# A change to a kernel

A Trainium2 kernel in Tile for eight cores. Each change is traced through the code before it is run; then its result is given, and at the end why.

## The inputs

From the reference program:

~~~python
D_MODEL = 1024
BATCH = 1
SEQ = 1024
DEPTH = 1
CHUNK = 128
GM_GROUPS = 8
GM_WIDTH = 512
GM_GROUP_DIM = GM_WIDTH // GM_GROUPS
N_HEADS = 8
N_KV_HEADS = 2
HEAD_DIM = 64
Q_PER_KV = N_HEADS // N_KV_HEADS
Q_WIDTH = N_HEADS * HEAD_DIM
KV_WIDTH = N_KV_HEADS * HEAD_DIM
WINDOW = 128
BLOCK = 128
N_BRANCH = 2
D_FF = ((-(-8 * D_MODEL // 3) + 255) // 256) * 256
IN_WIDTH = 2 * GM_WIDTH + Q_WIDTH + 2 * KV_WIDTH + N_BRANCH * D_MODEL
N_MOD = 6
EPS = 1e-6
NEG_INF = -1e30
kernel_name = "hybrid_gmlp_swa_alibi_adaln_encoder"
_drawn_inputs = setup_float32
def setup_float32(seed: int = 0) -> dict:
    key = jax.random.key(0)
    ks = jax.random.split(key, 20)
    f32 = jnp.float32
    def nrm(k, shape, scale):
        return jax.random.normal(k, shape, f32) * scale
    def gain(k, shape):
        return 1.0 + 0.02 * jax.random.normal(k, shape, f32)
    L, D = DEPTH, D_MODEL
    return {
        "x": nrm(ks[0], (BATCH, SEQ, D), 1.0),
        "c": nrm(ks[1], (BATCH, D), 1.0),
        "w_ada": nrm(ks[2], (L, D, N_MOD * D), 0.5 * D ** -0.5),
        "b_ada": nrm(ks[3], (L, N_MOD * D), 0.02),
        "norm1_g": gain(ks[4], (L, D)),
        "w_in": nrm(ks[5], (L, D, IN_WIDTH), D ** -0.5),
        "gm_v_g": gain(ks[6], (L, GM_WIDTH)),
        "gm_w_s": nrm(ks[7], (L, GM_GROUPS, CHUNK, CHUNK), CHUNK ** -0.5),
        "gm_b_s": gain(ks[8], (L, GM_GROUPS, CHUNK)),
        "q_norm_g": gain(ks[9], (L, HEAD_DIM)),
        "k_norm_g": gain(ks[10], (L, HEAD_DIM)),
        "attn_sink": nrm(ks[11], (L, N_HEADS), 0.5),
        "w_a": nrm(ks[12], (L, GM_WIDTH, D), GM_WIDTH ** -0.5),
        "w_b": nrm(ks[13], (L, Q_WIDTH, D), Q_WIDTH ** -0.5),
        "w_o": nrm(ks[14], (L, D, D), D ** -0.5),
        "norm2_g": gain(ks[15], (L, D)),
        "w_ffn_in": nrm(ks[16], (L, D, 2 * D_FF), D ** -0.5),
        "w_ffn_out": nrm(ks[17], (L, D_FF, D), D_FF ** -0.5),
    }
def setup_float32(seed=0):
    import zlib
    import numpy as np
    out = dict(_drawn_inputs(seed))
    spreads = {}
    factors = {'b_ada': 2.792,
     'norm1_g': 8.0,
     'gm_v_g': 8.0,
     'gm_b_s': 8.0,
     'q_norm_g': 8.0,
     'k_norm_g': 8.0,
     'attn_sink': 8.0,
     'norm2_g': 8.0}
    for name, (base, spread) in spreads.items():
        noise = np.random.default_rng([zlib.crc32(name.encode()), seed]).standard_normal(out[name].shape)
        drawn = base * np.exp(spread * noise) if base else spread * noise
        out[name] = __import__('jax').numpy.asarray(drawn.astype(out[name].dtype))
    for name, factor in factors.items():
        out[name] = (out[name] * factor).astype(out[name].dtype)
    return out
def setup_inputs():
    return {k: jnp.asarray(v).astype(jnp.bfloat16) for k, v in setup_float32(0).items()}
~~~

## The kernel

This version passes the check below.

~~~python
import numpy as np
import ml_dtypes
import concourse.bass as bass
import concourse.tile as tile
from concourse import mybir
from concourse.masks import make_identity
from concourse.replica_groups import logical_to_physical_core_id as l2p
from concourse.libnrt import get_dma_mask_from_physical, CoreAddress
F32 = mybir.dt.float32
BF = mybir.dt.bfloat16
ALU = mybir.AluOpType
AF = mybir.ActivationFunctionType
ET = mybir.EngineType
MUL, ADD, MIN, POW = ALU.mult, ALU.add, ALU.min, ALU.pow
EPS = 1e-6
NFT = 11
PIECES = ((0, 0, 256), (0, 256, 256), (1, 0, 256), (1, 256, 256))
def input_shard_spec():
    return {
        "x": (None, ("core_a", "core_b"), None),
        "gm_v_g": (None, "hbm"),
        "gm_w_s": (None, "hbm", None, None),
        "gm_b_s": (None, "hbm", None),
        "attn_sink": (None, "hbm"),
        "w_a": (None, None, "hbm"),
        "w_b": (None, None, "hbm"),
        "w_o": (None, "hbm", None),
        "w_ffn_out": (None, "hbm", None),
    }
def route(arm, dst_rank):
    base = arm.logical - arm.logical % 8
    to = l2p(base + dst_rank, arm.node_id_4)
    a = CoreAddress.from_physical(to)
    return dict(pid=a.pnc, routing_id=a.rid, dma_engine_mask=get_dma_mask_from_physical(arm.pa.phys, to))
def bias_table():
    tab = np.zeros((8, 128, 768), np.float32)
    for b in range(8):
        p0 = b - b % 2
        sc = 1.0 if b % 2 == 0 else 1.0 / 16
        q = np.arange(128)[:, None]
        s = np.arange(128)[None, :]
        for i in range(2):
            for kk in range(3):
                kb, qb = p0 - 1 + i + kk, p0 + i
                dist = np.abs(kb * 128 + s - qb * 128 - q)
                ok = (dist <= 128) & (0 <= kb < 8)
                tab[b, :, i * 384 + kk * 128:i * 384 + kk * 128 + 128] = np.where(ok, dist * sc, 1e30)
    return tab.reshape(1024, 768).astype(ml_dtypes.bfloat16)
def kernel(tc, ins, outs):
    nc = tc.nc
    V, S, G, PE, SP = nc.vector, nc.scalar, nc.gpsimd, nc.tensor, nc.sync
    out = outs[0]
    tab = nc.inline_tensor(bias_table(), name="bias_base")
    loads = []
    def after(d, other):
        tc.add_manual_dep(d.ins, other.ins.name, mybir.DependencyInfo(mybir.DependencyClass.Sync, mybir.DependencyReason.DATA), reason="queue depth")
    def load(dst, src, depth=4, dep=None):
        d = SP.dma_start(out=dst, in_=src)
        if dep is not None:
            after(d, dep)
        elif depth and len(loads) >= depth:
            after(d, loads[-depth])
        loads.append(d)
        return d
    def small(dst, src):
        SP.dma_start(out=dst, in_=src)
    with tc.sbuf_pool(name="sb", bufs=1) as sb, tc.sbuf_pool(name="wk", bufs=2) as wk, \
            tc.psum_pool(name="ps", bufs=8) as pp, \
            tc.manual_schedule(engines={ET.PE, ET.DVE, ET.Activation, ET.Pool, ET.SP}):
        def T(name, shape, dt=BF, on=None):
            return sb.tile(shape, dt, name=name, tag=on or name)
        def bank(shape, dt=F32):
            return pp.tile(shape, dt, name="bank", tag="bank")
        cs = T("cs", [128, 8]); ada1 = T("ada1", [128, 8, 256]); ada2 = T("ada2", [128, 8, 512])
        b1 = T("b1", [2, 128]); b2 = T("b2", [4, 128])
        xs = T("xs", [128, 2, 1024])
        wqkv = T("wqkv", [128, 8, 384]); wv = T("wv", [128, 8, 256]); wu = T("wu", [128, 8, 256])
        wga = T("wga", [128, 8, 512]); wgb = T("wgb", [128, 8, 512])
        ws = T("ws", [128, 4, 128]); wsT = T("wsT", [128, 4, 128])
        base = T("base", [128, 768]); bias = T("bias", [128, 4, 768])
        wa = T("wa", [128, 4, 512]); wb = T("wb", [128, 4, 512]); wo = T("wo", [128, 4, 1024])
        wfi = [T(f"wfi{c}", [128, 2, 8, 256]) for c in range(4)]
        wfos = []
        pack = T("pack", [8, 128]); pack2 = T("pack2", [10, 128]); sink = T("sink", [128, 4]); vgain = T("vgain", [128, 256])
        bsb = T("bsb", [128, 2, 128])
        rows1 = T("rows1", [16, 128]); rows2 = T("rows2", [32, 128])
        kv = T("kv", [128, 4, 192])
        svx = T("svx", [128, 2], F32); svr = T("svr", [128, 2], F32)
        ina = T("ina", [128, 2, 2, 128]); inb = T("inb", [128, 2, 2, 128])
        inar = T("inar", [128, 2, 2, 128]); inbr = T("inbr", [128, 2, 2, 128])
        prx = T("prx", [128, 2, 8, 128])
        erx = T("erx", [128, 2, 512])
        gat = [T(f"gat{q}", [128, 8, n]) for q, (blk, c0, n) in enumerate(PIECES)]
        xT = T("xT", [128, 2, 8, 128]); hT = T("hT", [128, 8, 256])
        S.dma_start(out=cs[:], in_=ins["c"][0, :].rearrange("(p k) -> p k", k=8))
        for i in (0, 1):
            S.dma_start(out=xs[:, i, :], in_=ins["x"][0, i * 128:i * 128 + 128, :])
        S.dma_start(out=pack[:], in_=ins["norm1_g"][0, :].rearrange("(k p) -> k p", p=128))
        pid = SP.partition_id()
        h = pid % 2
        wada = ins["w_ada"][0].rearrange("(p k) n -> p k n", k=8)
        for k in (0, 4):
            load(ada1[:, k:k + 4, :], wada[:, k:k + 4, bass.ds(pid * 256, 256)], depth=0)
        small(b1[:], ins["b_ada"][0, bass.ds(pid * 256, 256)].rearrange("(t f) -> t f", f=128))
        warm = T("warm", [128, 512])
        V.memset(warm[:], 0.0)
        ones = T("ones", [128, 1])
        V.memset(ones[:], 1.0)
        onesf = T("onesf", [128, 128], F32)
        V.memset(onesf[:], 1.0)
        nhalf = T("nhalf", [128, 12], F32)
        V.memset(nhalf[:], -0.5)
        idf = T("idf", [128, 128], F32); idb = T("idb", [128, 128])
        make_identity(nc, idf[:])
        V.tensor_copy(idb[:], idf[:])
        tiny = T("tiny", [128, 1], F32)
        S.activation(tiny[:], nhalf[:, 0:1], AF.Gelu_apprx_tanh)
        wt = bank([128, 512])
        def heat(n):
            for _ in range(n):
                PE.matmul(wt[:], warm[:, 0:128], warm[:], start=True, stop=True)
        heat(8)
        with tc.collective(replica_groups=[list(range(8))], sems=20,
                           shared_outs=[t[:] for t in (rows1, rows2, svr, inar, inbr, prx, erx, *gat)] + [kv[:, 0, :], kv[:, 3, :]]) as cc:
            sem = list(cc.sems)
            hp = G.partition_id() % 2
            nsem = [0]
            def newsem():
                nsem[0] += 1
                return sem[nsem[0] - 1]
            def p2p(*pairs):
                ss = [newsem() for _ in pairs]
                for arm in tc.SwitchCoreId([ET.Pool], n=128):
                    for (dst, src), s in zip(pairs, ss):
                        cc.remote_dma(dst, src, remote_sem=s, **route(arm, arm.logical % 8 ^ 1))
                for (dst, src), s in zip(pairs, ss):
                    cc.wait_inc(s, 16, acquire=[dst])
            def hops(arm, src_rank):
                return bin(get_dma_mask_from_physical(l2p(arm.logical - arm.logical % 8 + src_rank, arm.node_id_4), arm.pa.phys)).count("1")
            th = T("th", [128, 8], F32); thc = T("thc", [128, 8], F32); cb = T("cb", [128, 8])
            S.activation(th[:], cs[:], AF.Tanh, scale=0.5)
            V.tensor_scalar(thc[:], th[:], 0.5, 0.5, MUL, ADD)
            V.tensor_tensor(cb[:], thc[:], cs[:], MUL)
            xh = T("xh", [128, 2, 1024])
            ss = T("ssx", [128, 2, 2], F32); sm = T("smx", [128, 2], F32); rs = T("rsx", [128, 2], F32)
            for i in range(2):
                S.activation(xh[:, i, 0:512], xs[:, i, 0:512], AF.Square, accum_out=ss[:, i, 0:1])
                V.tensor_tensor_reduce(xh[:, i, 512:1024], xs[:, i, 512:1024], xs[:, i, 512:1024], 1.0, 0.0, MUL, ADD, accum_out=ss[:, i, 1:2])
            V.tensor_tensor(sm[:], ss[:, :, 0], ss[:, :, 1], ADD)
            V.tensor_scalar(sm[:], sm[:], 1.0 / 1024, EPS, MUL, ADD)
            G.tensor_tensor(rs[:], sm[:], nhalf[:, 0:2], POW)
            xr = [bank([128, 8, 128], BF) for _ in range(2)]
            for i in range(2):
                for k in range(8):
                    PE.transpose(xr[i][:, k, :], xs[:, i, k * 128:k * 128 + 128], idb[:])
            def gemv_mm(w, n):
                m = bank([128, n])
                for j in range(n):
                    for k in range(8):
                        PE.matmul(m[:, j:j + 1], w[:, k, j * 128:j * 128 + 128], cb[:, k:k + 1], start=k == 0, stop=k == 7)
                return m
            def gemv_t(m, n, name):
                ms = T("gm" + name, [128, n], F32)
                V.tensor_copy(ms[:], m[:])
                mr = bank([n, 128])
                PE.matmul(mr[:], ms[:], idf[:], start=True, stop=True)
                return mr
            def gemv_row(mr, n, b, name):
                row = T("row" + name, [n, 128])
                return row, V.tensor_tensor(row[:], mr[:], b[:], ADD)
            pk = bank([128, 8], BF)
            PE.transpose(pk[:], pack[:], idb[0:8, 0:8])
            vec = T("vec", [128, 8], F32)
            V.tensor_copy(vec[:], pk[:])
            row1, sent1 = gemv_row(gemv_t(gemv_mm(ada1, 2), 2, "1"), 2, b1, "1")
            inc = cc.remote_dma_broadcast_einops(rows1[:], row1[:], remote_sem=newsem(), repeat="R p f -> S (R p) f")
            cc.wait_inc(sem[0], inc, acquire=[rows1[:]])
            for i in range(2):
                V.tensor_scalar(xh[:, i, :], xs[:, i, :], rs[:, i:i + 1], None, MUL)
            w_in = ins["w_in"][0].rearrange("(k p) n -> p k n", p=128)
            load(wqkv[:, 0:4, 0:256], w_in[:, 0:4, bass.ds(1024 + h * 256, 256)], depth=0)
            for j in (0, 1):
                load(wqkv[:, :, 256 + j * 64:320 + j * 64], w_in[:, :, bass.ds(1536 + j * 128 + h * 64, 64)], depth=0)
            load(wv[:, 0:4, :], w_in[:, 0:4, bass.ds(512 + h * 256, 256)], dep=sent1)
            load(wqkv[:, 4:8, 0:256], w_in[:, 4:8, bass.ds(1024 + h * 256, 256)], depth=0)
            load(wv[:, 4:8, :], w_in[:, 4:8, bass.ds(512 + h * 256, 256)], depth=0)
            load(wu[:, 0:4, :], w_in[:, 0:4, bass.ds(h * 256, 256)])
            load(base[:], tab[bass.ds(pid * 128, 128), :])
            load(wu[:, 4:8, :], w_in[:, 4:8, bass.ds(h * 256, 256)])
            smalls = [(pack2[0:8, :], ins["norm2_g"][0, :].rearrange("(k p) -> k p", p=128))]
            for i, nm in enumerate(("q_norm_g", "k_norm_g")):
                smalls.append((pack2[8 + i:9 + i, :].rearrange("p (d n) -> p d n", d=2), ins[nm][0:1, :].unsqueeze(1).to_broadcast([1, 2, 64])))
            smalls.append((vgain[:], ins["gm_v_g"][0, :].partition_broadcast(128)))
            smalls.append((sink[:], ins["attn_sink"][0, :].partition_broadcast(128)))
            for par in (0, 1):
                smalls.append((bsb[par * 64:par * 64 + 64, :, :], ins["gm_b_s"][0].rearrange("(gp par) t -> par gp t", par=2)[par].partition_broadcast(64)))
            smalls.append((b2[:], ins["b_ada"][0, bass.ds(pid * 512 + 2048, 512)].rearrange("(t f) -> t f", f=128)))
            for w, col in ((wga, 1792), (wgb, 2816)):
                for k0 in (0, 2, 4, 6):
                    load(w[:, k0:k0 + 2, :], w_in[:, k0:k0 + 2, bass.ds(col + h * 512, 512)])
                    small(*smalls.pop(0))
                if w is wga:
                    load(ws[:], ins["gm_w_s"][0].rearrange("g t s -> t g s"))
            for k in (0, 2, 4, 6):
                load(ada2[:, k:k + 2, :], wada[:, k:k + 2, bass.ds(pid * 512 + 2048, 512)])
            for w, nm in ((wa, "w_a"), (wb, "w_b")):
                r = ins[nm][0]
                load(w[:, 0:2, :], r[bass.ds(h * 256, 256), :].rearrange("(k p) n -> p k n", p=128))
                load(w[:, 2:4, :], r[bass.ds(256 - h * 256, 256), :].rearrange("(k p) n -> p k n", p=128))
            for k in range(4):
                load(wo[:, k, :], ins["w_o"][0, k * 128:k * 128 + 128, :])
            w_fi = ins["w_ffn_in"][0].rearrange("(k p) n -> p k n", p=128)
            def load_fi(cs_):
                for c in cs_:
                    n = 256 if c < 5 else 128
                    if c >= 4:
                        wfi.append(T(f"wfi{c}", [128, 2, 8, n], on={4: "ada2", 5: "wu"}[c]))
                    for k0 in (0, 4):
                        for gu in (0, 1):
                            load(wfi[c][:, gu, k0:k0 + 4, :], w_fi[:, k0:k0 + 4, bass.ds(h * 1408 + gu * 2816 + c * 256, n)])
            def load_fo():
                for f0, nf, on in ((0, 2, "xs"), (2, 2, "xh"), (4, 2, "ada1"), (6, 2, "wv"), (8, 3, "wqkv")):
                    w = T(f"wfo{f0}", [128, nf, 1024], on=on)
                    src = ins["w_ffn_out"][0, f0 * 128:(f0 + nf) * 128, :].rearrange("(f p) n -> p f n", p=128)
                    load(w[:, :, 0:512], src[:, :, bass.ds(h * 512, 512)])
                    load(w[:, :, 512:1024], src[:, :, bass.ds(512 - h * 512, 512)])
                    for f in range(nf):
                        wfos.append(w[:, f, :])
            load_fi((0, 1, 2, 3))
            xp = [bank([128, 8, 128], BF) for _ in range(2)]
            for i in range(2):
                for k in range(8):
                    PE.transpose(xp[i][:, k, :], xh[:, i, k * 128:k * 128 + 128], idb[:])
            heat(2)
            md1 = bank([128, 16])
            PE.matmul(md1[:], rows1[:], idb[0:16, 0:16], start=True, stop=True)
            sh1 = T("sh1", [128, 8], F32); a1 = T("a1", [128, 8], F32)
            V.scalar_tensor_tensor(a1[:], md1[:, 8:16], 1.0, vec[:], ADD, MUL)
            V.tensor_copy(sh1[:], md1[:, 0:8])
            for k in range(8):
                for i in range(2):
                    if i == 0:
                        V.tensor_scalar(hT[:, k, 0:128], xp[0][:, k, :], a1[:, k:k + 1], sh1[:, k:k + 1], MUL, ADD)
                    else:
                        S.activation(hT[:, k, 128:256], xp[1][:, k, :], AF.Identity, bias=sh1[:, k:k + 1], scale=a1[:, k:k + 1])
            A = [bank([128, 384]) for _ in range(2)]
            VP = bank([128, 2, 256])
            for k in range(8):
                for i in range(2):
                    lhs = hT[:, k, i * 128:i * 128 + 128]
                    PE.matmul(A[i][:], lhs, wqkv[:, k, :], start=k == 0, stop=k == 7)
                    PE.matmul(VP[:, i, :], lhs, wv[:, k, :], start=k == 0 and i == 0, stop=k == 7 and i == 1)
            for j in range(2):
                S.activation(xT[:, j, :, :], xr[j][:], AF.Copy)
            for j in range(4):
                V.tensor_scalar(bias[:, j, :], base[:], 2.0 ** -(j + 1), None, MUL)
            uT = T("uT", [128, 2, 256])
            up = bank([128, 2, 256])
            for t in range(2):
                for k in range(8):
                    PE.matmul(up[:, t, :], wu[:, k, t * 128:t * 128 + 128], hT[:, k, :], start=k == 0, stop=k == 7)
            qk = T("qk", [128, 2, 6, 64])
            ssq = T("ssq", [128, 2, 5], F32); rq = T("rq", [128, 2, 5], F32)
            for i in range(2):
                sq = wk.tile([128, 5, 64], F32, name="sqq")
                S.activation(sq[:], A[i][:, 0:320], AF.Square)
                V.tensor_reduce(ssq[:, i, :], sq[:], mybir.AxisListType.X, ADD)
                V.tensor_scalar(ssq[:, i, :], ssq[:, i, :], 1.0 / 64, EPS, MUL, ADD)
                G.tensor_tensor(rq[:, i, :], ssq[:, i, :], nhalf[:, 0:5], POW)
            gv = T("gv", [128, 2, 256])
            S.activation(gv[:], VP[:], AF.Gelu_apprx_tanh)
            vh = T("vh", [128, 2, 256])
            for i in range(2):
                V.tensor_tensor_reduce(vh[:, i, :], gv[:, i, :], gv[:, i, :], 1.0, 0.0, MUL, ADD, accum_out=svx[:, i:i + 1])
            for i in range(2):
                S.activation(kv[:, 1 + i, 128:192], A[i][:, 320:384], AF.Copy)
            for i in range(2):
                V.tensor_tensor(qk[:, i, 0:5, :], A[i][:, 0:320].rearrange("p (a b) -> p a b", b=64), rq[:, i, :].unsqueeze(2).to_broadcast([128, 5, 64]), MUL)
                V.tensor_copy(qk[:, i, 5, :], qk[:, i, 4, :])
            p2p((svr[:], svx[:]))
            S.activation(uT[:], up[:], AF.Gelu_apprx_tanh)
            S.activation(tiny[:], nhalf[:, 0:1], AF.Exp)
            tg = [T("tga", [128, 2, 4, 128]), T("tgb", [128, 2, 4, 128])]
            def gate_mm(s, blk):
                w = (wga, wgb)[s]
                gp = bank([128, 4, 128])
                for t in range(4):
                    for k in range(8):
                        PE.matmul(gp[:, t, :], w[:, k, t * 128:t * 128 + 128], hT[:, k, blk * 128:blk * 128 + 128], start=k == 0, stop=k == 7)
                return gp
            def gate(s, blk, gp=None):
                S.activation(tg[s][:, blk, :, :], (gp or gate_mm(s, blk))[:], AF.Tanh, scale=0.5)
            gate(0, 0)
            pk2 = bank([128, 10], BF)
            PE.transpose(pk2[:], pack2[:], idb[0:10, 0:10])
            vec2 = T("vec2", [128, 10], F32)
            V.tensor_copy(vec2[:], pk2[:])
            gqk = T("gqk", [128, 1], F32)
            V.scalar_tensor_tensor(gqk[:], vec2[:, 8:9], -0.125, vec2[:, 9:10], MUL, MUL)
            qT = T("qT", [128, 2, 2, 128])
            tk = bank([128, 2, 128], BF)
            tq = bank([128, 2, 2, 128], BF)
            for i in range(2):
                PE.transpose(tk[:, i, :], qk[:, i, 4:6, :].rearrange("p a b -> p (a b)"), idb[:])
            for i in range(2):
                for hh in range(2):
                    PE.transpose(tq[:, i, hh, :], qk[:, i, 2 * hh:2 * hh + 2, :].rearrange("p a b -> p (a b)"), idb[:])
            V.tensor_copy(kv[:, 1:3, 0:128], tk[:])
            s = newsem()
            for arm in tc.SwitchCoreId([ET.Pool], n=128):
                r = arm.logical % 8
                cc.remote_dma(kv[:, 3, :], kv[:, 1, :], remote_sem=s, **route(arm, (r + 6) % 8))
                cc.remote_dma(kv[:, 0, :], kv[:, 2, :], remote_sem=s, **route(arm, (r + 2) % 8))
                cc.wait_inc(s, hops(arm, (r + 6) % 8) + hops(arm, (r + 2) % 8), acquire=[kv[:, 0, :], kv[:, 3, :]])
            V.tensor_scalar(qT[:], tq[:], gqk[:, 0:1], None, MUL)
            wsp = bank([128, 4, 128], BF)
            for g in range(4):
                PE.transpose(wsp[:, g, :], ws[:, g, :], idb[:])
            S.activation(wsT[:], wsp[:], AF.Copy)
            svt = T("svt", [128, 2], F32); rv = T("rv", [128, 2], F32)
            V.tensor_tensor(svt[:], svr[:], svx[:], ADD)
            V.tensor_scalar(svt[:], svt[:], 1.0 / 512, EPS, MUL, ADD)
            G.tensor_tensor(rv[:], svt[:], nhalf[:, 0:2], POW)
            for i in range(2):
                V.scalar_tensor_tensor(vh[:, i, :], gv[:, i, :], rv[:, i:i + 1], vgain[:], MUL, MUL)
            l2 = [T(f"l2{j}", [128, 385], F32) for j in range(4)]
            nsink = T("nsink", [128, 4], F32)
            V.tensor_scalar(nsink[:], sink[:], -1.0, None, MUL)
            for j in range(4):
                V.tensor_copy(l2[j][:, 384:385], nsink[:, j:j + 1])
            gate(0, 1)
            pr = T("pr", [128, 2, 4, 385])
            mn = T("mn", [128, 2, 4], F32); den = T("den", [128, 2, 4], F32); rd = T("rd", [128, 2, 4], F32)
            heads = [(i, j) for i in range(2) for j in range(4)]
            def recip(i, j):
                V.reciprocal(rd[:, i, j:j + 1], den[:, i, j:j + 1])
            def scale(i, j):
                V.tensor_scalar(pr[:, i, j, 0:384], pr[:, i, j, 0:384], rd[:, i, j:j + 1], None, MUL)
            Ls = []
            def logit(i, j):
                L = bank([128, 384])
                p0 = (j % 2) * 64
                PE.matmul(L[:], qT[p0:p0 + 64, i, j // 2, :], kv[p0:p0 + 64, i:i + 3, 0:128], start=True, stop=True)
                Ls.append(L)
            for n in range(6):
                logit(*heads[n])
            gp1 = gate_mm(1, 0)
            for n in (6, 7):
                logit(*heads[n])
            m2 = gemv_mm(ada2, 4)
            Ms = []
            pT = T("pT", [128, 2, 3, 4, 128])
            def ptrans(i):
                for hh in range(2):
                    tp = bank([128, 2, 3, 128], BF)
                    for jj in range(2):
                        for kb in range(3):
                            PE.transpose(tp[:, jj, kb, :], pr[:, i, 2 * hh + jj, kb * 128:kb * 128 + 128], idb[:])
                    dst = pT[:, i, :, 2 * hh:2 * hh + 2, :].rearrange("p k j q -> p j k q")
                    if hh == 0:
                        V.tensor_copy(dst, tp[:])
                    else:
                        S.activation(dst, tp[:], AF.Copy)
            for n, (i, j) in enumerate(heads):
                if n >= 2:
                    recip(*heads[n - 2])
                V.tensor_tensor_reduce(l2[j][:, 0:384], Ls[n][:], bias[:, j, i * 384:i * 384 + 384], 1.0, nsink[:, j:j + 1], ADD, MIN, accum_out=mn[:, i, j:j + 1])
                S.activation(pr[:, i, j, :], l2[j][:], AF.Exp, bias=mn[:, i, j:j + 1], scale=-1.0, accum_out=den[:, i, j:j + 1])
                if n >= 2:
                    scale(*heads[n - 2])
                if n == 3:
                    gate(1, 0, gp1)
                    m2r = gemv_t(m2, 4, "2")
                    for i2 in range(2):
                        M = bank([128, 2, 128])
                        for g in range(4):
                            PE.matmul(M[(g % 2) * 64:(g % 2) * 64 + 64, g // 2, :], vh[:, i2, g * 64:g * 64 + 64], wsT[:, g, :], start=True, stop=True)
                        Ms.append(M)
                if n == 4:
                    row2, _ = gemv_row(m2r, 4, b2, "2")
                    s = newsem()
                    inc = cc.remote_dma_broadcast_einops(rows2[:], row2[:], remote_sem=s, repeat="R p f -> S (R p) f")
                    cc.wait_inc(s, inc, acquire=[rows2[:]])
                if n == 5:
                    ts = [wk.tile([128, 2, 128], F32, name="gm") for _ in range(2)]
                    for i2 in range(2):
                        V.tensor_tensor(ts[i2][:], Ms[i2][:], bsb[:], ADD)
                    for i2 in range(2):
                        V.tensor_tensor(ina[:, i2, :, :], ts[i2][:], uT[:, :, i2 * 128:i2 * 128 + 128], MUL)
                    p2p((inar[:], ina[:]))
                if n == 6:
                    ptrans(0)
            recip(*heads[6])
            recip(*heads[7])
            scale(*heads[6])
            scale(*heads[7])
            load_fi((4, 5))
            load_fo()
            def av(i):
                O = bank([128, 2, 128])
                for par in range(2):
                    for kb in range(3):
                        PE.matmul(O[par * 64:par * 64 + 64, :, :], kv[:, i + kb, 128:192], pT[:, i, kb, par::2, :], start=kb == 0, stop=kb == 2)
                V.tensor_copy(inb[:, i, :, :], O[:])
                p2p((inbr[:, i, :, :], inb[:, i, :, :]))
            ma = T("ma", [128, 2, 4, 128])
            mT = T("mT", [128, 2, 4, 128])
            def merge(s, blk):
                w, own, rcv = ((wa, ina, inar), (wb, inb, inbr))[s]
                n = 4 if s == 0 else 2
                for t0 in range(0, 4, n):
                    ab = bank([128, n, 128])
                    for t in range(n):
                        for k in range(4):
                            rhs = own[:, blk, k, :] if k < 2 else rcv[:, blk, k - 2, :]
                            PE.matmul(ab[:, t, :], w[:, k, (t0 + t) * 128:(t0 + t + 1) * 128], rhs, start=k == 0, stop=k == 3)
                    dst = (ma, mT)[s][:, blk, t0:t0 + n, :]
                    V.scalar_tensor_tensor(dst, tg[s][:, blk, t0:t0 + n, :], 1.0, ab[:], ADD, MUL)
                    if s == 1:
                        V.tensor_tensor(dst, dst, ma[:, blk, t0:t0 + n, :], ADD)
            gate(1, 1)
            av(0)
            merge(0, 0)
            md2 = bank([128, 32])
            PE.matmul(md2[:], rows2[:], idb[0:32, 0:32], start=True, stop=True)
            gt1h = T("gt1h", [128, 8], F32); sh2 = T("sh2", [128, 8], F32); a2 = T("a2", [128, 8], F32)
            V.tensor_scalar(gt1h[:], md2[:, 0:8], 0.5, None, MUL)
            V.tensor_copy(sh2[:], md2[:, 8:16])
            V.scalar_tensor_tensor(a2[:], md2[:, 16:24], 1.0, vec2[:, 0:8], ADD, MUL)
            ptrans(1)
            S.activation(tiny[:], nhalf[:, 0:1], AF.Silu)
            merge(1, 0)
            av(1)
            ptx = T("ptx", [128, 2, 8, 128])
            x1 = T("x1", [128, 2, 8, 128], on="wga")
            xa = T("xa", [128, 2, 8, 129], on="pr")
            hx = T("hx", [128, 2, 8, 129], on="pT")
            x1b = T("x1b", [128, 2, 4, 128])
            for blk in range(2):
                V.tensor_copy(hx[:, blk, :, 128], sh2[:])
                V.tensor_copy(xa[:, blk, :, 128], sh2[:])
            def wout(blk):
                po = [bank([128, 4, 128]) for _ in range(2)]
                for k0 in (0, 2):
                    for half in range(2):
                        for d in range(4):
                            for k in (k0, k0 + 1):
                                PE.matmul(po[half][:, d, :], wo[:, k, (half * 4 + d) * 128:(half * 4 + d + 1) * 128], mT[:, blk, k, :], start=k == 0 and d == 0, stop=k == 3 and d == 3)
                V.tensor_tensor(ptx[:, blk, 0:4, :], po[0][:], gt1h[:, 0:4].unsqueeze(2).to_broadcast([128, 4, 128]), MUL)
                for d in range(4, 8):
                    S.activation(ptx[:, blk, d, :], po[1][:, d - 4, :], AF.Copy, scale=gt1h[:, d:d + 1])
                p2p(*[(prx[:, blk, hf * 4:hf * 4 + 4, :], ptx[:, blk, hf * 4:hf * 4 + 4, :]) for hf in range(2)])
                for hf in range(2):
                    V.tensor_tensor(x1[:, blk, hf * 4:hf * 4 + 4, :], ptx[:, blk, hf * 4:hf * 4 + 4, :], xT[:, blk, hf * 4:hf * 4 + 4, :], ADD)
            rst = [T(f"rst{b}", [128, 128], F32) for b in range(2)]
            sq1s = []
            def fold(blk):
                sq1 = wk.tile([128, 8, 128], BF, name="sq1")
                sq1s.append(sq1)
                for hf in range(2):
                    sl = slice(hf * 4, hf * 4 + 4)
                    V.tensor_tensor(x1[:, blk, sl, :], x1[:, blk, sl, :], prx[:, blk, sl, :], ADD)
                    S.activation(sq1[:, sl, :], x1[:, blk, sl, :], AF.Square)
                V.tensor_tensor(xa[:, blk, 0:4, 0:128], x1[:, blk, 0:4, :], a2[:, 0:4].unsqueeze(2).to_broadcast([128, 4, 128]), MUL)
                for d in range(4, 8):
                    S.activation(xa[:, blk, d, 0:128], x1[:, blk, d, :], AF.Copy, scale=a2[:, d:d + 1])
                G.tensor_copy(x1b[:, blk, :, :], x1[:, blk, bass.ds(hp * 4, 4), :])
            def stats(blk):
                st = bank([128, 1])
                for d in range(8):
                    PE.matmul(st[:], sq1s[blk][:, d, :], ones[:], start=d == 0, stop=d == 7)
                ms = wk.tile([128, 1], F32, name="ms2"); r2 = wk.tile([128, 1], F32, name="r2")
                V.tensor_scalar(ms[:], st[:], 1.0 / 1024, EPS, MUL, ADD)
                G.tensor_tensor(r2[:], ms[:], nhalf[:, 0:1], POW)
                dg = wk.tile([128, 128], F32, name="dg")
                V.tensor_scalar(dg[:], idf[:], r2[:, 0:1], None, MUL)
                return dg
            def norm_mm(dg):
                rp = bank([128, 128])
                PE.matmul(rp[:], onesf[:], dg[:], start=True, stop=True)
                return rp
            def norm(blk, rp):
                S.activation(rst[blk][:], rp[:], AF.Copy)
                for hf in range(2):
                    sl = slice(hf * 4, hf * 4 + 4)
                    V.tensor_tensor(hx[:, blk, sl, 0:128], xa[:, blk, sl, 0:128], rst[blk][:].unsqueeze(1).to_broadcast([128, 4, 128]), MUL)
            act = T("act", [128, 2, NFT, 128], on="bias")
            def ffn_in(blk, p, raw=False):
                gu = bank([128, 2, 129])
                for s in range(2):
                    for k in range(8):
                        PE.matmul(gu[:, s, :], wfi[p // 2][:, s, k, (p % 2) * 128:(p % 2) * 128 + 128], (xa if raw else hx)[:, blk, k, :], start=k == 0, stop=k == 7)
                return gu
            todo = []
            def finish(keep=0):
                while len(todo) > keep:
                    blk, p, u, bu, sg = todo.pop(0)
                    V.scalar_tensor_tensor(act[:, blk, p, :], u, bu, sg[:], ADD, MUL)
            def ffn_act(blk, p, gu, raw=False):
                bg = wk.tile([128, 1], F32, name="bg", bufs=4)
                sg = wk.tile([128, 128], F32, name="sg", bufs=4)
                V.tensor_copy(bg[:], gu[:, 0, 128:129])
                g, u = gu[:, 0, 0:128], gu[:, 1, 0:128]
                if raw:
                    gr = wk.tile([128, 2, 128], F32, name="gr", bufs=3)
                    V.tensor_tensor(gr[:], gu[:, :, 0:128], rst[blk][:].unsqueeze(1).to_broadcast([128, 2, 128]), MUL)
                    g, u = gr[:, 0, :], gr[:, 1, :]
                S.activation(sg[:], g, AF.Silu, bias=bg[:, 0:1])
                todo.append((blk, p, u, gu[:, 1, 128:129], sg))
                finish(1)
            def residual(blk):
                tx = bank([128, 4, 128], BF)
                for d in range(4):
                    PE.transpose(tx[:, d, :], x1b[:, blk, d, :], idb[:])
                S.activation(x1t[:, blk, :], tx[:].rearrange("p a b -> p (a b)"), AF.Copy)
            def mm(blk, c0, n):
                op = bank([128, n])
                for f in range(NFT):
                    PE.matmul(op[:], act[:, blk, f, :], wfos[f][:, c0:c0 + n], start=f == 0, stop=f == NFT - 1)
                return op
            def ffn_out_other(blk):
                for c0 in (0, 256):
                    op = mm(blk, 512 + c0, 256)
                    S.activation(etx[:, blk, c0:c0 + 256], op[:], AF.Copy)
                    p2p((erx[:, blk, c0:c0 + 256], etx[:, blk, c0:c0 + 256]))
            def ffn_out_own(blk):
                bs = wk.tile([128, 512], F32, name="bs", bufs=1)
                for c0 in (0, 256):
                    sl = slice(c0, c0 + 256)
                    V.tensor_tensor(bs[:, sl], erx[:, blk, sl], gt2[:, sl], MUL)
                    V.tensor_tensor(bs[:, sl], bs[:, sl], x1t[:, blk, sl], ADD)
                for q, (b, c0, n) in enumerate(PIECES):
                    if b != blk:
                        continue
                    op = mm(blk, c0, n)
                    tm = wk.tile([128, 256], F32, name="tm")
                    V.tensor_tensor(tm[:, 0:n], op[:], gt2[:, c0:c0 + n], MUL)
                    V.tensor_tensor(gat[q][:, 0, :], tm[:, 0:n], bs[:, c0:c0 + n], ADD)
                mine = [(q, newsem()) for q, (b, c0, n) in enumerate(PIECES) if b == blk]
                for arm in tc.SwitchCoreId([ET.Pool], n=128):
                    r = arm.logical % 8
                    for q, s in mine:
                        if r:
                            cc.remote_dma(gat[q][:, r, :], gat[q][:, 0, :], remote_sem=s, **route(arm, 0))
                        else:
                            cc.wait_inc(s, sum(hops(arm, o) for o in range(1, 8)), acquire=[gat[q][:, 1:8, :]])
                for q, s in mine:
                    b, c0, n = PIECES[q]
                    dst = out[0].rearrange("(a b p) (hh c) -> b p a hh c", b=2, p=128, hh=2)[blk][:, :, :, c0:c0 + n]
                    src = gat[q][:].rearrange("p (a hh) c -> p a hh c", hh=2)
                    for hh in range(2):
                        SP.dma_start(out=dst[:, :, hh, :], in_=src[:, :, hh, :], cond=pid < 1)
            wout(0)
            merge(0, 1)
            merge(1, 1)
            fold(0)
            wout(1)
            x1t = T("x1t", [128, 2, 512], on="tga")
            etx = T("etx", [128, 2, 512], on="tgb")
            gt2 = T("gt2", [128, 512], F32, on="mT")
            dg0 = stats(0)
            sel = T("sel", [32, 4, 128])
            gus = [ffn_in(0, p, True) for p in range(2)]
            rp0 = norm_mm(dg0)
            gus += [ffn_in(0, p, True) for p in range(2, 4)]
            norm(0, rp0)
            for p in range(3):
                ffn_act(0, p, gus[p], True)
            fold(1)
            G.tensor_copy(sel[:], idb[0:32, bass.ds(hp * 4 + 24, 4)].unsqueeze(2).to_broadcast([32, 4, 128]))
            ffn_act(0, 3, gus[3], True)
            for p in range(4, 9):
                ffn_act(0, p, ffn_in(0, p))
            gb = bank([128, 4, 128])
            for j in range(4):
                PE.matmul(gb[:, j, :], sel[:, j, :], rows2[:], start=True, stop=True)
            S.activation(gt2[:], gb[:].rearrange("p a b -> p (a b)"), AF.Copy)
            dg1 = stats(1)
            for p in range(9, NFT):
                ffn_act(0, p, ffn_in(0, p))
            finish()
            for blk in range(2):
                residual(blk)
            ffn_out_other(0)
            norm(1, norm_mm(dg1))
            ffn_out_own(0)
            for p in range(NFT):
                ffn_act(1, p, ffn_in(1, p))
            finish()
            ffn_out_other(1)
            ffn_out_own(1)
~~~

## The check

Each version is built for the chip and then run in the instruction-level simulator with its race detector on. The run must end, and the outputs must be finite and agree with the reference within bounds. A version can fail by a data race, a semaphore race, a deadlock, NaN or inf, wrong values, a read of memory that it has not written, or a refusal by the build. The simulator fills memory that was never written with NaN and refuses most reads of bytes that still belong to an earlier tile. Tile gives a tile its slot at its first write; tiles of one tag take their slots in the order in which the code first writes them, while other ready work may be reordered; a deadlock over slots is found when the kernel is built.

## Change 1, to the kernel above

~~~diff
--- before.py
+++ after.py
@@ -18,6 +18,8 @@
 def input_shard_spec():
     return {
         "x": (None, ("core_a", "core_b"), None),
+        "c": (None, ("core_a", "core_b", "hbm")),
+        "w_ada": (None, ("core_a", "core_b", "hbm"), None),
         "gm_v_g": (None, "hbm"),
         "gm_w_s": (None, "hbm", None, None),
         "gm_b_s": (None, "hbm", None),
@@ -71,8 +73,7 @@
             return sb.tile(shape, dt, name=name, tag=on or name)
         def bank(shape, dt=F32):
             return pp.tile(shape, dt, name="bank", tag="bank")
-        cs = T("cs", [128, 8]); ada1 = T("ada1", [128, 8, 256]); ada2 = T("ada2", [128, 8, 512])
-        b1 = T("b1", [2, 128]); b2 = T("b2", [4, 128])
+        cs = T("cs", [128, 1]); ada1 = T("ada1", [128, 2048]); ada2 = T("ada2", [128, 4096])
         xs = T("xs", [128, 2, 1024])
         wqkv = T("wqkv", [128, 8, 384]); wv = T("wv", [128, 8, 256]); wu = T("wu", [128, 8, 256])
         wga = T("wga", [128, 8, 512]); wgb = T("wgb", [128, 8, 512])
@@ -81,9 +82,9 @@
         wa = T("wa", [128, 4, 512]); wb = T("wb", [128, 4, 512]); wo = T("wo", [128, 4, 1024])
         wfi = [T(f"wfi{c}", [128, 2, 8, 256]) for c in range(4)]
         wfos = []
-        pack = T("pack", [8, 128]); pack2 = T("pack2", [10, 128]); sink = T("sink", [128, 4]); vgain = T("vgain", [128, 256])
+        pack = T("pack", [24, 128]); pack2 = T("pack2", [42, 128]); sink = T("sink", [128, 4]); vgain = T("vgain", [128, 256])
         bsb = T("bsb", [128, 2, 128])
-        rows1 = T("rows1", [16, 128]); rows2 = T("rows2", [32, 128])
+        all1 = T("all1", [128, 8, 16], F32); all2 = T("all2", [128, 8, 32], F32)
         kv = T("kv", [128, 4, 192])
         svx = T("svx", [128, 2], F32); svr = T("svr", [128, 2], F32)
         ina = T("ina", [128, 2, 2, 128]); inb = T("inb", [128, 2, 2, 128])
@@ -92,22 +93,24 @@
         erx = T("erx", [128, 2, 512])
         gat = [T(f"gat{q}", [128, 8, n]) for q, (blk, c0, n) in enumerate(PIECES)]
         xT = T("xT", [128, 2, 8, 128]); hT = T("hT", [128, 8, 256])
-        S.dma_start(out=cs[:], in_=ins["c"][0, :].rearrange("(p k) -> p k", k=8))
+        w_ada = ins["w_ada"][0]
+        SP.dma_start(out=cs[:], in_=ins["c"][0, :].unsqueeze(1))
+        for k in (0, 1024):
+            S.dma_start(out=ada1[:, k:k + 1024], in_=w_ada[:, k:k + 1024])
         for i in (0, 1):
-            S.dma_start(out=xs[:, i, :], in_=ins["x"][0, i * 128:i * 128 + 128, :])
-        S.dma_start(out=pack[:], in_=ins["norm1_g"][0, :].rearrange("(k p) -> k p", p=128))
+            small(xs[:, i, :], ins["x"][0, i * 128:i * 128 + 128, :])
+        small(pack[0:8, :], ins["norm1_g"][0, :].rearrange("(k p) -> k p", p=128))
+        small(pack[8:24, :], ins["b_ada"][0, 0:2048].rearrange("(k p) -> k p", p=128))
         pid = SP.partition_id()
         h = pid % 2
-        wada = ins["w_ada"][0].rearrange("(p k) n -> p k n", k=8)
-        for k in (0, 4):
-            load(ada1[:, k:k + 4, :], wada[:, k:k + 4, bass.ds(pid * 256, 256)], depth=0)
-        small(b1[:], ins["b_ada"][0, bass.ds(pid * 256, 256)].rearrange("(t f) -> t f", f=128))
         warm = T("warm", [128, 512])
         V.memset(warm[:], 0.0)
         ones = T("ones", [128, 1])
         V.memset(ones[:], 1.0)
         onesf = T("onesf", [128, 128], F32)
         V.memset(onesf[:], 1.0)
+        oneb = T("oneb", [128, 128])
+        V.memset(oneb[:], 1.0)
         nhalf = T("nhalf", [128, 12], F32)
         V.memset(nhalf[:], -0.5)
         idf = T("idf", [128, 128], F32); idb = T("idb", [128, 128])
@@ -121,7 +124,7 @@
                 PE.matmul(wt[:], warm[:, 0:128], warm[:], start=True, stop=True)
         heat(8)
         with tc.collective(replica_groups=[list(range(8))], sems=20,
-                           shared_outs=[t[:] for t in (rows1, rows2, svr, inar, inbr, prx, erx, *gat)] + [kv[:, 0, :], kv[:, 3, :]]) as cc:
+                           shared_outs=[t[:] for t in (all1, all2, svr, inar, inbr, prx, erx, *gat)] + [kv[:, 0, :], kv[:, 3, :]]) as cc:
             sem = list(cc.sems)
             hp = G.partition_id() % 2
             nsem = [0]
@@ -137,46 +140,55 @@
                     cc.wait_inc(s, 16, acquire=[dst])
             def hops(arm, src_rank):
                 return bin(get_dma_mask_from_physical(l2p(arm.logical - arm.logical % 8 + src_rank, arm.node_id_4), arm.pa.phys)).count("1")
-            th = T("th", [128, 8], F32); thc = T("thc", [128, 8], F32); cb = T("cb", [128, 8])
+            th = T("th", [128, 1], F32); thc = T("thc", [128, 1], F32); cb = T("cb", [128, 1])
             S.activation(th[:], cs[:], AF.Tanh, scale=0.5)
             V.tensor_scalar(thc[:], th[:], 0.5, 0.5, MUL, ADD)
             V.tensor_tensor(cb[:], thc[:], cs[:], MUL)
             xh = T("xh", [128, 2, 1024])
             ss = T("ssx", [128, 2, 2], F32); sm = T("smx", [128, 2], F32); rs = T("rsx", [128, 2], F32)
-            for i in range(2):
+            def sumsq(i):
                 S.activation(xh[:, i, 0:512], xs[:, i, 0:512], AF.Square, accum_out=ss[:, i, 0:1])
                 V.tensor_tensor_reduce(xh[:, i, 512:1024], xs[:, i, 512:1024], xs[:, i, 512:1024], 1.0, 0.0, MUL, ADD, accum_out=ss[:, i, 1:2])
-            V.tensor_tensor(sm[:], ss[:, :, 0], ss[:, :, 1], ADD)
-            V.tensor_scalar(sm[:], sm[:], 1.0 / 1024, EPS, MUL, ADD)
-            G.tensor_tensor(rs[:], sm[:], nhalf[:, 0:2], POW)
+            def rstd(i):
+                V.tensor_tensor(sm[:, i:i + 1], ss[:, i, 0:1], ss[:, i, 1:2], ADD)
+                V.tensor_scalar(sm[:, i:i + 1], sm[:, i:i + 1], 1.0 / 1024, EPS, MUL, ADD)
+                G.tensor_tensor(rs[:, i:i + 1], sm[:, i:i + 1], nhalf[:, 0:1], POW)
             xr = [bank([128, 8, 128], BF) for _ in range(2)]
-            for i in range(2):
+            xp = [bank([128, 8, 128], BF) for _ in range(2)]
+            def xtrans(dst, src, i):
                 for k in range(8):
-                    PE.transpose(xr[i][:, k, :], xs[:, i, k * 128:k * 128 + 128], idb[:])
-            def gemv_mm(w, n):
+                    PE.transpose(dst[i][:, k, :], src[:, i, k * 128:k * 128 + 128], idb[:])
+            def gemv(w, n):
                 m = bank([128, n])
                 for j in range(n):
-                    for k in range(8):
-                        PE.matmul(m[:, j:j + 1], w[:, k, j * 128:j * 128 + 128], cb[:, k:k + 1], start=k == 0, stop=k == 7)
+                    PE.matmul(m[:, j:j + 1], w[:, j * 128:j * 128 + 128], cb[:], start=True, stop=True)
                 return m
-            def gemv_t(m, n, name):
-                ms = T("gm" + name, [128, n], F32)
-                V.tensor_copy(ms[:], m[:])
-                mr = bank([n, 128])
-                PE.matmul(mr[:], ms[:], idf[:], start=True, stop=True)
-                return mr
-            def gemv_row(mr, n, b, name):
-                row = T("row" + name, [n, 128])
-                return row, V.tensor_tensor(row[:], mr[:], b[:], ADD)
-            pk = bank([128, 8], BF)
-            PE.transpose(pk[:], pack[:], idb[0:8, 0:8])
-            vec = T("vec", [128, 8], F32)
+            def spread(m, every, n, name):
+                part = T("gm" + name, [128, n], F32)
+                d = V.tensor_copy(part[:], m[:])
+                sm_ = newsem()
+                inc = cc.remote_dma_broadcast_einops(every[:], part[:], remote_sem=sm_, repeat="R p f -> S p R f")
+                return d, lambda: cc.wait_inc(sm_, inc, acquire=[every[:]])
+            def gather_mod(every, n, bias_, name):
+                t = T("md" + name, [128, n], F32)
+                V.tensor_reduce(t[:], every[:].rearrange("p r f -> p f r"), mybir.AxisListType.X, ADD)
+                V.tensor_tensor(t[:], t[:], bias_, ADD)
+                return t
+            sent1, got1 = spread(gemv(ada1, 16), all1, 16, "1")
+            sumsq(0)
+            rstd(0)
+            sumsq(1)
+            rstd(1)
+            xtrans(xr, xs, 0)
+            xtrans(xr, xs, 1)
+            pk = bank([128, 24], BF)
+            PE.transpose(pk[:], pack[:], idb[0:24, 0:24])
+            vec = T("vec", [128, 24], F32)
             V.tensor_copy(vec[:], pk[:])
-            row1, sent1 = gemv_row(gemv_t(gemv_mm(ada1, 2), 2, "1"), 2, b1, "1")
-            inc = cc.remote_dma_broadcast_einops(rows1[:], row1[:], remote_sem=newsem(), repeat="R p f -> S (R p) f")
-            cc.wait_inc(sem[0], inc, acquire=[rows1[:]])
+            V.tensor_scalar(vec[:, 16:24], vec[:, 16:24], 1.0, None, ADD)
             for i in range(2):
                 V.tensor_scalar(xh[:, i, :], xs[:, i, :], rs[:, i:i + 1], None, MUL)
+            got1()
             w_in = ins["w_in"][0].rearrange("(k p) n -> p k n", p=128)
             load(wqkv[:, 0:4, 0:256], w_in[:, 0:4, bass.ds(1024 + h * 256, 256)], depth=0)
             for j in (0, 1):
@@ -194,15 +206,15 @@
             smalls.append((sink[:], ins["attn_sink"][0, :].partition_broadcast(128)))
             for par in (0, 1):
                 smalls.append((bsb[par * 64:par * 64 + 64, :, :], ins["gm_b_s"][0].rearrange("(gp par) t -> par gp t", par=2)[par].partition_broadcast(64)))
-            smalls.append((b2[:], ins["b_ada"][0, bass.ds(pid * 512 + 2048, 512)].rearrange("(t f) -> t f", f=128)))
+            smalls.append((pack2[10:42, :], ins["b_ada"][0, 2048:6144].rearrange("(k p) -> k p", p=128)))
             for w, col in ((wga, 1792), (wgb, 2816)):
                 for k0 in (0, 2, 4, 6):
                     load(w[:, k0:k0 + 2, :], w_in[:, k0:k0 + 2, bass.ds(col + h * 512, 512)])
                     small(*smalls.pop(0))
                 if w is wga:
                     load(ws[:], ins["gm_w_s"][0].rearrange("g t s -> t g s"))
-            for k in (0, 2, 4, 6):
-                load(ada2[:, k:k + 2, :], wada[:, k:k + 2, bass.ds(pid * 512 + 2048, 512)])
+            for k in range(0, 4096, 1024):
+                load(ada2[:, k:k + 1024], w_ada[:, 2048 + k:3072 + k])
             for w, nm in ((wa, "w_a"), (wb, "w_b")):
                 r = ins[nm][0]
                 load(w[:, 0:2, :], r[bass.ds(h * 256, 256), :].rearrange("(k p) n -> p k n", p=128))
@@ -227,16 +239,13 @@
                     for f in range(nf):
                         wfos.append(w[:, f, :])
             load_fi((0, 1, 2, 3))
-            xp = [bank([128, 8, 128], BF) for _ in range(2)]
-            for i in range(2):
-                for k in range(8):
-                    PE.transpose(xp[i][:, k, :], xh[:, i, k * 128:k * 128 + 128], idb[:])
             heat(2)
-            md1 = bank([128, 16])
-            PE.matmul(md1[:], rows1[:], idb[0:16, 0:16], start=True, stop=True)
-            sh1 = T("sh1", [128, 8], F32); a1 = T("a1", [128, 8], F32)
-            V.scalar_tensor_tensor(a1[:], md1[:, 8:16], 1.0, vec[:], ADD, MUL)
-            V.tensor_copy(sh1[:], md1[:, 0:8])
+            for i in range(2):
+                xtrans(xp, xh, i)
+            md1 = gather_mod(all1, 16, vec[:, 8:24], "1")
+            sh1 = md1[:, 0:8]
+            a1 = T("a1", [128, 8], F32)
+            V.tensor_tensor(a1[:], md1[:, 8:16], vec[:, 0:8], MUL)
             for k in range(8):
                 for i in range(2):
                     if i == 0:
@@ -291,10 +300,11 @@
             def gate(s, blk, gp=None):
                 S.activation(tg[s][:, blk, :, :], (gp or gate_mm(s, blk))[:], AF.Tanh, scale=0.5)
             gate(0, 0)
-            pk2 = bank([128, 10], BF)
-            PE.transpose(pk2[:], pack2[:], idb[0:10, 0:10])
-            vec2 = T("vec2", [128, 10], F32)
+            pk2 = bank([128, 42], BF)
+            PE.transpose(pk2[:], pack2[:], idb[0:42, 0:42])
+            vec2 = T("vec2", [128, 42], F32)
             V.tensor_copy(vec2[:], pk2[:])
+            V.tensor_scalar(vec2[:, 26:34], vec2[:, 26:34], 1.0, None, ADD)
             gqk = T("gqk", [128, 1], F32)
             V.scalar_tensor_tensor(gqk[:], vec2[:, 8:9], -0.125, vec2[:, 9:10], MUL, MUL)
             qT = T("qT", [128, 2, 2, 128])
@@ -347,7 +357,7 @@
             gp1 = gate_mm(1, 0)
             for n in (6, 7):
                 logit(*heads[n])
-            m2 = gemv_mm(ada2, 4)
+            m2 = gemv(ada2, 32)
             Ms = []
             pT = T("pT", [128, 2, 3, 4, 128])
             def ptrans(i):
@@ -370,17 +380,12 @@
                     scale(*heads[n - 2])
                 if n == 3:
                     gate(1, 0, gp1)
-                    m2r = gemv_t(m2, 4, "2")
+                    _, got2 = spread(m2, all2, 32, "2")
                     for i2 in range(2):
                         M = bank([128, 2, 128])
                         for g in range(4):
                             PE.matmul(M[(g % 2) * 64:(g % 2) * 64 + 64, g // 2, :], vh[:, i2, g * 64:g * 64 + 64], wsT[:, g, :], start=True, stop=True)
                         Ms.append(M)
-                if n == 4:
-                    row2, _ = gemv_row(m2r, 4, b2, "2")
-                    s = newsem()
-                    inc = cc.remote_dma_broadcast_einops(rows2[:], row2[:], remote_sem=s, repeat="R p f -> S (R p) f")
-                    cc.wait_inc(s, inc, acquire=[rows2[:]])
                 if n == 5:
                     ts = [wk.tile([128, 2, 128], F32, name="gm") for _ in range(2)]
                     for i2 in range(2):
@@ -388,6 +393,7 @@
                     for i2 in range(2):
                         V.tensor_tensor(ina[:, i2, :, :], ts[i2][:], uT[:, :, i2 * 128:i2 * 128 + 128], MUL)
                     p2p((inar[:], ina[:]))
+                    got2()
                 if n == 6:
                     ptrans(0)
             recip(*heads[6])
@@ -421,12 +427,12 @@
             gate(1, 1)
             av(0)
             merge(0, 0)
-            md2 = bank([128, 32])
-            PE.matmul(md2[:], rows2[:], idb[0:32, 0:32], start=True, stop=True)
-            gt1h = T("gt1h", [128, 8], F32); sh2 = T("sh2", [128, 8], F32); a2 = T("a2", [128, 8], F32)
+            md2 = gather_mod(all2, 32, vec2[:, 10:42], "2")
+            gt1h = T("gt1h", [128, 8], F32); a2 = T("a2", [128, 8], F32); gsel = T("gsel", [128, 4], F32)
+            sh2 = md2[:, 8:16]
             V.tensor_scalar(gt1h[:], md2[:, 0:8], 0.5, None, MUL)
-            V.tensor_copy(sh2[:], md2[:, 8:16])
-            V.scalar_tensor_tensor(a2[:], md2[:, 16:24], 1.0, vec2[:, 0:8], ADD, MUL)
+            V.tensor_tensor(a2[:], md2[:, 16:24], vec2[:, 0:8], MUL)
+            G.tensor_copy(gsel[:], md2[:, bass.ds(hp * 4 + 24, 4)])
             ptrans(1)
             S.activation(tiny[:], nhalf[:, 0:1], AF.Silu)
             merge(1, 0)
@@ -437,8 +443,8 @@
             hx = T("hx", [128, 2, 8, 129], on="pT")
             x1b = T("x1b", [128, 2, 4, 128])
             for blk in range(2):
-                V.tensor_copy(hx[:, blk, :, 128], sh2[:])
-                V.tensor_copy(xa[:, blk, :, 128], sh2[:])
+                V.tensor_copy(hx[:, blk, :, 128], sh2)
+                V.tensor_copy(xa[:, blk, :, 128], sh2)
             def wout(blk):
                 po = [bank([128, 4, 128]) for _ in range(2)]
                 for k0 in (0, 2):
@@ -559,7 +565,7 @@
             etx = T("etx", [128, 2, 512], on="tgb")
             gt2 = T("gt2", [128, 512], F32, on="mT")
             dg0 = stats(0)
-            sel = T("sel", [32, 4, 128])
+            gd = T("gd", [128, 4, 128], on="base")
             gus = [ffn_in(0, p, True) for p in range(2)]
             rp0 = norm_mm(dg0)
             gus += [ffn_in(0, p, True) for p in range(2, 4)]
@@ -567,13 +573,13 @@
             for p in range(3):
                 ffn_act(0, p, gus[p], True)
             fold(1)
-            G.tensor_copy(sel[:], idb[0:32, bass.ds(hp * 4 + 24, 4)].unsqueeze(2).to_broadcast([32, 4, 128]))
             ffn_act(0, 3, gus[3], True)
+            for j in range(4):
+                V.tensor_scalar(gd[:, j, :], idb[:], gsel[:, j:j + 1], None, MUL)
             for p in range(4, 9):
                 ffn_act(0, p, ffn_in(0, p))
             gb = bank([128, 4, 128])
-            for j in range(4):
-                PE.matmul(gb[:, j, :], sel[:, j, :], rows2[:], start=True, stop=True)
+            PE.matmul(gb[:], oneb[:], gd[:], start=True, stop=True)
             S.activation(gt2[:], gb[:].rearrange("p a b -> p (a b)"), AF.Copy)
             dg1 = stats(1)
             for p in range(9, NFT):
~~~

### Trace

1. The diff, hunk by hunk.
 - `input_shard_spec`: `c` and the D axis of `w_ada` are split over three mesh axes.
 - Declarations: `cs` [128,1], `ada1` [128,2048], `ada2` [128,4096]; `b1`, `b2` go; `pack` has 24 rows and `pack2` 42; `rows1`/`rows2` become fp32 `all1` [128,8,16] and `all2` [128,8,32].
 - First loads: `cs`, `xs`, `pack` on SP, `ada1` on S; new `oneb`.
 - `shared_outs` takes the new names.
 - `gemv`, `spread`, `gather_mod` replace three helpers; `xp` is declared earlier; the norm is split per block; the wait becomes `got1()`.
 - Last of `smalls` is `pack2[10:42]`; `ada2` is loaded in four column pieces.
 - `md1`, `sh1`, `a1`, `vec2`, `md2`, `a2`, `gsel` are rebuilt; `got2()` goes after the `ina` exchange.
 - `sel` becomes `gd` on tag `base`, with one matmul into `gb`.

2. Shards. `x` over `core_a`, `core_b` gives 256 rows from 1024, so those two axes make 4, and `hbm` (pairs) makes 8. `c` then has 1024/8 = 128 values and `w_ada` 128 rows per core. Both use the same axis tuple, so row p of the weights meets value p of `c`. A sum over cores does not depend on rank order. `b_ada` stays whole; the earlier code sliced it by `pid`.

3. GEMV arithmetic. `PE.matmul(m[:, j:j + 1], w[:, j * 128:j * 128 + 128], cb[:], start=True, stop=True)`: K=128, M=128, N=1. For j=0, 7 and 15, output partition p of column j is feature j*128+p. Does start at j=1 destroy column 0? The Trainium skill's PSUM page says `first_mm` clears bits, not data, over the bank; no column is accumulated a second time, so column 0 keeps its value. 32 fp32 columns are 128 bytes of a bank.

4. Exchange layout. The old pattern `R p f -> S (R p) f` put rank R's two rows at 2R in 16 rows. `S p R f` puts a [128,16] part at `all1[:, R, :]`, 64 contiguous bytes per partition, with partitions in dim 0. Eight ranks fill all of [128,8,16], and likewise `all2`. Does `tensor_reduce` read a slot nobody wrote? R covers 0..7 including the own rank, as it had to for `rows1`, whose matmul read all 16 rows. The expected count comes from the call that sends, as `inc`. The internals of that call are not printed.

5. First modulation. `vec` columns: 0:8 gain, 8:16 shift bias, 16:24 scale bias, with 1.0 added to 16:24. `gather_mod(all1, 16, vec[:, 8:24], "1")` reduces view `p f r` over r, then adds bias. So `md1[:,8:16]` is 1+scale, and `a1` equals the former (scale+1)*gain. `sh1 = md1[:, 0:8]` is an fp32 SBUF slice, legal as per-partition bias and scalar.

6. Second modulation. `vec2` bias starts at 10: gate 10:18, shift 18:26, scale 26:34, second gate 34:42. The added 1.0 lands on 26:34, which is columns 16:24 of `md2`, used by `a2`. `gt1h` takes 0:8, `sh2` 8:16; both match. The transposes use identities of 24 and 42 for inputs of 24 and 42 partitions. All eight `smalls` are popped: norm2, q, k, vgain, sink, two bsb, then the bias. The eighth pop is at `wgb`, k0=6. The `pk2` transpose now waits for that DMA; SP depends only on earlier loads and on `sent1`, so no loop forms.

7. `sent1`. It is the V copy of the GEMV result. It needs `ada1` (S queue), `cs` and work on PE. `load(wv..., dep=sent1)` therefore waits for something that needs no later SP load. `loads` now lacks the two ada entries; six entries exist before the first depth-4 test at `wu`, so index -4 exists.

8. Waits. Pool order: send part 1, `rs` for blocks 0 and 1, then the wait of `got1`. V makes `xh` after `rs`, and `gather_mod` after `got1`. Could a core wait for a send held behind its own wait? Each core's send precedes its wait and needs only local data. For `got2`: send at n==3, then the `ina` exchange at n==5 with its own wait, then `got2`. All cores issue the same order, and `ina` needs `Ms`, `uT`, not `all2`. V reads `all2` only after `merge(0, 0)`, behind the acquire.

9. Semaphores. Count: 2 spreads, svr, kv, ina, av 2, wout 4, other 4, final 4: 19 of 20. Each has its own index, in the same order on every core.

10. PSUM slots. First writes: `wt`, m, `xr0`, `xr1`, pk, `xp0`, `xp1`. m and pk are freed by V copies. After `heat(2)` `wt` is free; `xr`, `xp`, A0, A1, VP make 7, and `up` 8. `heat(2)` comes before `xp`'s first write, yet `wt` already owns a slot, so it blocks nothing. Later: six logits, `gp1`, L6 fill eight; L7 takes L0's slot after n=0, `m2` L1's after n=1. V reaches the `m2` copy at n==3, after both. The removed `mr` and `md2` only free banks.

11. Reused tags. wfi4 fits `ada2` (4096 elements each), wfo4 fits `ada1` (2048), and their loads are issued after `gemv(ada2, 32)` in code; Tile makes them wait for those reads. `gd` needs 1024 bytes in `base`'s 1536; `base` is last read by the four `bias` products, long before.

12. Second gate. `gsel` copies `md2` columns 24+4hp..+3 on Pool, SBUF to SBUF. Its input comes from V after `got2`, earlier in Pool's queue, so Pool does not wait on itself. `gd[:, j, :]` = identity times `gsel[:, j]`; ones.T @ gd gives `gb[m,j,n]` = gsel[n,j], feature (4hp+j)*128+n. N=512 fp32 fills exactly one bank. The bf16 rounding equals that of the former `rows2`. `oneb` is memset before the collective.

13. Space. Gone: about 2.5 KiB (`b1`, `b2`, rows, `sel`). Added: 512+1024+256 and about 400 bytes. No growth.

14. `xs` on SP, `ada1` on S: `sumsq`, the transposes and `gemv` read them under Tile's dependencies. The split norm keeps the formula per column, `rs[:, i:i + 1]`.

15. Nothing found fails. The riskiest access is the strided remote write into `all2` and its later read; it is closed by `cc.wait_inc(sm_, inc, acquire=[every[:]])`, called as `got2()` before `gather_mod`. The remaining doubt is whether the broadcast helper takes the new pattern. The forecast is a pass.

Verdict before the run: it passes the check (chance of passing: 83 in 100).

### Result

The version passed the check.

## Why change 1 passed

A near version deadlocked:

~~~text
concourse.bass_interp.DeadlockException: Deadlock detected!
Tile bank_1112 (needed by I-1113, InstMatmult from kernel.py::353) is waiting for a slot of tag 'bank' (without tag= or offset=, a tile's tag is its name) of pool 'ps' (bufs=8); all of that tag's slots are held by bank_1065, bank_1067, bank_1069, bank_1071, bank_1073, bank_1075, bank_1077, bank_1110.
Tile wfi4_1347 (needed by I-1348, InstDMACopy from kernel.py::60) is waiting for a slot of tag 'ada2' of pool 'sb' (bufs=1); all of that tag's slots are held by ada2_107.
If the tiles on a line above must be live at the same time, raise bufs= for their tag or give some of them another tag.
[cut]
~~~

From that version to this one:

~~~diff
--- before.py
+++ after.py
@@ -358,5 +358,5 @@
             for n in (6, 7):
                 logit(*heads[n])
-            _, got2 = spread(gemv(ada2, 32), all2, 32, "2")
+            m2 = gemv(ada2, 32)
             Ms = []
             pT = T("pT", [128, 2, 3, 4, 128])
@@ -381,4 +381,5 @@
                 if n == 3:
                     gate(1, 0, gp1)
+                    _, got2 = spread(m2, all2, 32, "2")
                     for i2 in range(2):
                         M = bank([128, 2, 128])
~~~

The change could most easily have broken in PSUM slots around the head loop. Six logits, `gp1` and the seventh logit fill all eight `bank` slots. The eighth logit needs the first one's slot, freed by V's `tensor_tensor_reduce` at n=0; `m2` needs the second's, freed at n=1. `spread` begins with a V instruction, `V.tensor_copy(part[:], m[:])`, so its place in V's queue matters.

This version issues only `m2 = gemv(ada2, 32)` before the loop and calls `spread(m2, all2, 32, "2")` at n==3, after V's reductions for n=0 to 3.

The near version called `spread` before the loop. V's copy then stood ahead of every reduction and waited for the gemv. On PE the gemv stood behind the eighth logit, which waited for a slot that only V's later reduction frees. The message fits: seven consecutive holders plus `bank_1110`, with `bank_1112` waiting. Counting `gp1`'s 32 matmuls after `bank_1077` makes `bank_1110` the seventh logit and `bank_1112` the eighth; by the line numbers of the diff above, line 353 is the matmul in `logit`. `wfi4_1347` waits for `ada2_107` because the gemv that reads it never ran. The deciding rule comes from the code: `manual_schedule` lists DVE and PE, so their written order holds.

On a chip. No chip run of this version is shown, and a pass in the simulator leaves that open.

The trace in hindsight. Step 10 decided it: "V reaches the `m2` copy at n==3, after both" is exactly what the near version lacks.

Step 8 is false in "then the wait of `got1`" as an entry of Pool order, and in "with its own wait, then `got2`": in these places `wait_inc` without `block_collective=True` puts nothing on Pool. It makes later accesses of the `acquire` buffers wait. Step 12 repeats this in "after `got2`, earlier in Pool's queue"; the copy into `gsel` is held by its dependence on `md2`, and through it on the acquire of `all2`.

The recounts of 19 semaphores, six loads before `wu` and eight `smalls` hold. Step 4 noted that the broadcast helper's internals are not printed; the pass settles step 15's doubt about the new pattern.

To carry over. When a helper that begins with a copy out of PSUM is moved in a manually scheduled kernel, check whether that copy now stands, on its engine, ahead of the instructions that free the banks its own producer is queued behind.
